# A change to a kernel

A Trainium2 kernel in Tile. Each change is traced through the code before it is run; then its result is given, and at the end why.

## The inputs

From the reference program:

~~~python
D_MODEL = 1024
BATCH = 1
SEQ = 512
DEPTH = 1
HEAD_DIM = 64
FOX_HEADS = 8
NSA_HEADS = 8
NSA_KV_HEADS = 2
CMP_BLOCK = 32
CMP_STRIDE = 16
CMP_HIDDEN = 256
SLC_BLOCK = 64
SLC_TOPK = 16
WINDOW = 512
Q_BLOCK = 128
N_GROUPS = 4
EXPERTS_PER_GROUP = 4
N_EXPERTS = N_GROUPS * EXPERTS_PER_GROUP
TOP_K_IN_GROUP = 2
D_EXPERT = 512
RMS_EPS = 1e-6
NEG_INF = -1e30
FORCE_SCORE = 1e4
FOX_W = FOX_HEADS * HEAD_DIM
NSA_W = NSA_HEADS * HEAD_DIM
NSA_KV_W = NSA_KV_HEADS * HEAD_DIM
IN_COLS = (FOX_W, FOX_W, FOX_W, FOX_HEADS,
           NSA_W, NSA_KV_W, NSA_KV_W, NSA_KV_W, NSA_KV_W, NSA_KV_W, NSA_KV_W, 3 * NSA_HEADS,
           D_MODEL, D_MODEL)
D_IN = sum(IN_COLS)
A_HEADS = 8
A_HEAD_DIM = 64
A_WIDTH = A_HEADS * A_HEAD_DIM
DECAY_LORA = 64
ICLR_LORA = 64
DECAY_SCALE = 0.6065306597
GN_EPS = 64e-5
B_HEADS = 8
QK_NOPE_DIM = 64
QK_ROPE_DIM = 32
V_HEAD_DIM = 64
Q_LORA_RANK = 256
KV_LORA_RANK = 128
B_WIDTH = B_HEADS * V_HEAD_DIM
ROPE_THETA = 10000.0
NORM_EPS = 1e-6
def setup_inputs(seed=0):
    out = dict(first_inputs(seed))
    for name, value in second_inputs(seed + 1).items():
        if name != "x":
            out[name + "_2"] = value
    return out
def setup_inputs(seed=0):
    import zlib
    import numpy as np
    out = dict(_drawn_inputs(seed))
    spreads = {}
    factors = {'fox_q_g': 6.794,
     'fox_k_g': 3.632,
     'nsa_q_g': 7.496,
     'nsa_k_g': 5.155,
     'b_router': 8.0,
     'b_gate_2': 23.002,
     'k_k_2': 47.704,
     'gn_bias_2': 57.281,
     'g_q_2': 8.0,
     'g_kv_2': 6.847,
     'w0_2': 3.307,
     'w_decay_up_2': 5.807,
     'w_iclr_up_2': 2.775,
     'k_a_2': 8.0,
     'gn_gain_2': 8.0}
    for name, (base, spread) in spreads.items():
        noise = np.random.default_rng([zlib.crc32(name.encode()), seed]).standard_normal(out[name].shape)
        drawn = base * np.exp(spread * noise) if base else spread * noise
        out[name] = __import__('jax').numpy.asarray(drawn.astype(out[name].dtype))
    for name, factor in factors.items():
        out[name] = (out[name] * factor).astype(out[name].dtype)
    return out
~~~

## The kernel

This version passes the check below. Parts that the changes do not touch are left out, as marked.

~~~python
import math
from contextlib import ExitStack
import numpy as np
import concourse.bass as bass
import concourse.tile as tile
from concourse import mybir
from concourse._compat import with_exitstack
FT = mybir.dt.float32
FR = mybir.dt.float32r
F16 = mybir.dt.float16
BF = mybir.dt.bfloat16
I32 = mybir.dt.int32
AF = mybir.ActivationFunctionType
OP = mybir.AluOpType
# ... lines 15 to 17 left out
S = 512
D = 1024
NT = 4
BIG = 1e30
PSC = 1024.0
NS = 96
RA = 20
RB = 9
LA, LH, CX, GE = (4,6,3,2)
YB = 2
EM = {mybir.EngineType.PE, mybir.EngineType.DVE, mybir.EngineType.Activation}
# ... lines 29 to 32 left out
class Ctx:
    def __init__(self, tc, es):
        self.tc, self.nc, self.es = tc, tc.nc, es
        self.cst = es.enter_context(tc.tile_pool(name="cst", bufs=1))
        self.sm = None
        self.turn, self.share = 0, SHARE
        self.cv = {}
        self.ps = es.enter_context(tc.tile_pool(name="ps", bufs=1, space=PSUM))
        self.dram = es.enter_context(tc.tile_pool(name="dr", bufs=1, space=DRAM))
        self.wp = None
    def bank(self, tag, shape, dt=FT):
        bufs = {"mm": 2, "s": 2, "pt": 2, "pv": 1, "x": 1}[tag]
        return self.ps.tile(shape, dt, name=tag, tag=tag, bufs=bufs)
    def small(self, es, name, side=None):
        self.sm = es.enter_context(self.tc.tile_pool(name=name, bufs=2, side=side, reuse_waits="tile"))
    def open_weights(self, es, raw, parts):
        self.wp = es.enter_context(self.tc.tile_pool(name="wp", bufs=1, reuse_waits="tile"))
        self.raw_bufs, self.part_bufs = raw, parts
    def rsqrt(self, v, shape, mul, eps, name):
        nc = self.nc
        t = self.sm.tile(shape, FT, name="rs_t")
        h = self.sm.tile(shape, FT, name="rs_h")
        a = self.sm.tile(shape, FT, name="rs_a")
        y = self.sm.tile(shape, FT, name=name + "_y", bufs=1)
        nc.vector.tensor_scalar(t, v, mul, eps, op0=OP.mult, op1=OP.add)
        nc.vector.tensor_scalar(h, t, -0.5, None, op0=OP.mult)
        yi = y.bitcast(I32)
        nc.vector.tensor_scalar(yi, t.bitcast(I32), 1, None, op0=OP.logical_shift_right)
        nc.vector.tensor_scalar(yi, yi, -1, 0x5F3759DF, op0=OP.mult, op1=OP.add)
        for _ in range(3):
            if shape[-1] == 1:
                nc.vector.scalar_tensor_tensor(a, y, y, h, op0=OP.mult, op1=OP.mult)
            else:
                nc.vector.tensor_mul(a, y, y)
                nc.vector.tensor_mul(a, a, h)
            nc.vector.scalar_tensor_tensor(y, a, 1.5, y, op0=OP.add, op1=OP.mult)
        return y
    def split(self, hi, lo, src, scale=1.0):
        nc = self.nc
        nc.scalar.activation(hi, src, AF.Copy, scale=scale)
        if isinstance(scale, float) and scale == 1.0:
            nc.vector.tensor_sub(lo, src, hi.bitcast(FT))
        else:
            nc.vector.scalar_tensor_tensor(lo, src, scale, hi.bitcast(FT), op0=OP.mult, op1=OP.subtract)
# ... lines 77 to 98 left out
    def linear(self, xh, xl, w, c0, n, emit):
        loads, products = self.linear_steps(xh, xl, w, c0, n, emit)
        for _, f in loads + products:
            f()
    def linear_steps(self, xh, xl, w, c0, n, emit, raws=()):
        K = w.shape[0]
        g = 4 if n <= 256 else 2
        ws, bank = [], {}
        def load(k0):
            ws.extend(self.weight_piece(w[k0:k0 + 128 * g, c0:c0 + n].rearrange("(k p) n -> p k n", p=128), [g, n],
                                        raws[k0 // (128 * g)] if raws else None))
        def product(i, k):
            if k == 0:
                bank[0] = self.bank("mm", [128, 512])[:, :n]
            ts = slice(128 * i, 128 * i + 128)
            h, l = (x[k] if isinstance(x, list) else x[:, k] for x in ((xh, xl) if xl is not None else xh()))
            self.mm3(bank[0], h[:, ts], l[:, ts], *ws[k], k == 0, k == K // 128 - 1)
# ... lines 116 to 119 left out
    def channel_steps(self, xh, xl, w, c0, n, emit):
        K = w.shape[0]
        ws, bank = [], {}
        def load(k0):
            ws.extend(self.weight_piece(w[k0:k0 + 512, c0:c0 + n].rearrange("(k p) n -> p k n", p=128), [4, n]))
        def product(a, k):
            if k == 0:
                bank[0] = self.bank("mm", [128, S])
            h, l = (x[k] if isinstance(x, list) else x[:, k] for x in ((xh, xl) if xl is not None else xh()))
            self.mm3(bank[0], *(x[:, 128 * a:128 * a + 128] for x in ws[k]), h, l, k == 0, k == K // 128 - 1)
# ... lines 130 to 133 left out
    def merge_channels(self, room, x, w, gd, md, mh, ml):
        nc = self.nc
        for c0 in range(0, D, 256):
            g, m = {}, {}
            for a in range(c0 // 128, c0 // 128 + 2):
                g[a], m[a] = (room() for _ in range(2))
                nc.sync.dma_start(g[a], gd[128 * a:128 * a + 128])
                nc.sync.dma_start(m[a], md[128 * a:128 * a + 128])
            def emit(a, ps, g=g, m=m):
                nc.vector.scalar_tensor_tensor(g[a], g[a], 1.0, ps, op0=OP.add, op1=OP.mult)
                nc.vector.tensor_add(m[a], m[a], g[a])
                self.split(mh[:, a], ml[:, a], m[a], 0.5)
            loads, products = self.channel_steps(*x, w, c0, 256, emit)
            for _, f in loads + products:
                f()
    def silu2_to_dram(self, pool, dst, scale=lambda i: 0.5):
        def emit(i, ps):
            sg = pool.tile([128, 512], FT, name="sg", bufs=4)
            n = ps.shape[1]
            self.nc.scalar.activation(sg[:, :n], ps, AF.Tanh, scale=scale(i))
# ... lines 154 to 156 left out
    def token_T(self, o, hi, lo, *tiles):
        nc = self.nc
        for i in tiles or range(NT):
# ... lines 160 to 162 left out
            ts = slice(128 * i, 128 * i + 128)
            nc.scalar.activation(hi[:, :, ts], pt, AF.Copy)
            for k in range(4):
                nc.vector.tensor_sub(lo[k][:, ts], pt[:, k], hi[:, k, ts].bitcast(FT))
    def merge(self, pool, tag, bufs, x, w, gd, md, mix, mh, ml):
        nc = self.nc
        late = []
        for c0 in (0, 512):
            g = [pool.tile([128, 512], FT, name="g", tag=tag, bufs=bufs) for _ in range(NT)]
# ... lines 172 to 175 left out
            def turn(i, k0, m):
                pt = self.bank("pt", [128, 4, 128])
                for k in range(4):
                    nc.tensor.transpose(pt[:, k], m[:, 128 * k:128 * k + 128], self.ident)
                ts = slice(128 * i, 128 * i + 128)
                self.split(mh[:, k0:k0 + 4, ts], ml[:, k0:k0 + 4, ts], pt, 0.5)
            def emit(i, ps, c0=c0, g=g, m=m):
                nc.vector.scalar_tensor_tensor(g[i], g[i], 1.0, ps, op0=OP.add, op1=OP.mult)
                nc.vector.tensor_add(m[i], m[i], g[i])
                late.append(lambda: turn(i, c0 // 128, m[i]))
            loads, products = self.linear_steps(x, None, w, c0, 512, emit)
            for _, f in loads:
                f()
            for n, (_, f) in enumerate(products):
                if n % 4 == 1 and len(late) > 1:
                    late.pop(0)()
# ... lines 192 to 209 stand in the diff
                pt = self.bank("pt", [128, 4, 128])
                for k in range(4):
# ... lines 212 to 229 stand in the diff
        for i in range(NT):
            self.nc.tensor.matmul(ps[:n, 128 * i:128 * i + 128], self.r[:, i:i + 1].to_broadcast([128, n]), self.ident,
                                  start=True, stop=True)
        self.nc.scalar.activation(t, ps[:n], AF.Copy)
    def constants(self):
        nc, cst = self.nc, self.cst
        relf = self.sm.tile([128, 128], FT, name="relf", bufs=1)
        nc.gpsimd.iota(relf, pattern=[[-1, 128]], base=0, channel_multiplier=1, allow_small_or_imprecise_dtypes=True)
        self.ident = cst.tile([128, 128], FT)
        nc.vector.tensor_scalar(self.ident, relf, 0.0, None, op0=OP.is_equal)
        self.identb = cst.tile([128, 128], BF)
        nc.vector.tensor_copy(self.identb, self.ident)
        self.maskb = cst.tile([128, 128], BF)
        nc.vector.tensor_scalar(self.maskb, relf, 0.0, BIG, op0=OP.is_lt, op1=OP.mult)
    def vectors(self, spec, bank="pt"):
        nc = self.nc
        total = sum(1 if dup else ap.shape[0] // 128 for _, ap, dup in spec)
# ... lines 247 to 263 left out
class Fill:
    def __init__(self, jobs, room):
        self.debt, groups = 0.0, []
        for name, (loads, products) in jobs.items():
            if loads or not groups:
                groups.append((loads, []))
            groups[-1][1].extend((name, *p) for p in products)
        self.steps = [(None, 0, f) for _, f in groups[0][0]]
        for n, (now, products) in enumerate(groups):
            loads = list(groups[n + 1][0]) if n + 1 < len(groups) else []
            left = room - sum(t for t, _ in now)
            every = max(1, len(products) // (len(loads) + 1))
            for k, s in enumerate(products):
                self.steps.append(s)
                if k % every == every - 1 and loads and loads[0][0] <= left:
                    left -= loads[0][0]
                    self.steps.append((None, 0, loads.pop(0)[1]))
            self.steps += [(None, 0, f) for _, f in loads]
    def pull(self, time):
        self.debt += time
        while self.steps and self.debt > 0:
            _, t, f = self.steps.pop(0)
            self.debt -= t
            f()
    def until(self, name):
        while any(s[0] == name or name is None for s in self.steps):
            self.steps.pop(0)[2]()
        self.debt = 0.0
class Attention:
    def __init__(self, c, pool):
        self.c, self.pool = c, pool
    def scaled(self, src, r):
        two = self.pool.tile([128, NT, 2, 64], FT, name="two", bufs=2)
        self.c.nc.vector.tensor_mul(two, src, r[:, :, :, None].to_broadcast([128, NT, 2, 64]))
        return two
    def twice(self, src, r):
        return self.scaled(src[:, :, None, :].to_broadcast([128, NT, 2, 64]), r.to_broadcast([128, NT, 2]))
    def turned(self, two):
        c, nc = self.c, self.c.nc
        pt = c.bank("x", [128, S])
        for i in range(NT):
            nc.tensor.transpose(pt[:, 128 * i:128 * i + 128], two[:, i].rearrange("p a b -> p (a b)"), c.ident)
        return pt
    def queries(self, two, gcol):
        c, nc = self.c, self.c.nc
        pt = self.turned(two)
# ... lines 310 to 317 left out
    def keys(self, two, gcol):
        c = self.c
        pt = self.turned(two)
        hi = self.pool.tile([128, S], FR, name="kh", bufs=2)
        lo = self.pool.tile([128, S], FR, name="kl", bufs=2)
# ... lines 323 to 335 left out
    def values(self, z, nh, pool, name):
        c, nc = self.c, self.c.nc
        mx = c.sm.tile([128, 1], FT, name="vmx")
        def first():
# ... lines 340 to 363 left out
        live = {}
# ... lines 365 to 381 left out
    def _scores(self, live, u, n, tiles):
# ... lines 383 to 386 left out
        spans, last = [], None
        for i in tiles:
# ... lines 389 to 396 left out
            if last is None:
                last = group()
            else:
                with tc.issue_after(last.ins):
                    last = group()
# ... lines 402 to 424 left out
    def _values(self, live, u, n, tiles, jobs):
        c, nc, tc = self.c, self.c.nc, self.c.tc
        _, v, done = jobs[n]
# ... lines 428 to 431 left out
        pv, last = live["pv"]
        for i in tiles:
# ... lines 434 to 441 left out
            if last is None:
                last = group()
            else:
                with tc.issue_after(last.ins):
                    last = group()
# ... lines 447 to 461 left out
def first_mixer(c, I, at, hh, hl):
# ... lines 463 to 466 left out
    startup.enter_context(tc.manual_schedule(engines={mybir.EngineType.PE, mybir.EngineType.DVE, mybir.EngineType.Activation}))
    c.constants()
    def big(name, tag):
        return at.tile([128, NT, 512], FT, name=name, tag=tag, bufs=1)
# ... lines 471 to 479 left out
    x, xgs, scr = [x[i // 2][:, i % 2] for i in range(4)], [x[3][:, i] for i in range(2)], x[2][:, 1]
# ... lines 481 to 484 left out
    raws = [c.wp.tile([128, 4, 256], FT, name="raw", bufs=c.raw_bufs) for _ in range(2)]
# ... lines 486 to 489 left out
    steps = [c.linear_steps(hh, hl, w_in, 2056 + a, 256, lambda i, ps, a=a: nc.scalar.activation(
# ... lines 491 to 493 left out
    gain = c.sm.tile([128, 8], FT, name="gcol", bufs=1)
    nc.vector.tensor_copy(gain, pt[:, :8])
    ms = c.sm.tile([128, NT], FT, name="ms")
    def load(j):
        steps[j // 2][0][j % 2][1]()
    def products(a, i, k0):
        for _, f in steps[a][1][8 * i + k0:8 * i + k0 + 4]:
            f()
    def turn(i, q):
        pt = c.bank("pt", [128, 4, 128])
        for k in range(4):
            nc.tensor.transpose(pt[:, k], x[i][:, 512 * q + 128 * k:512 * q + 128 * k + 128], c.ident)
        nc.vector.tensor_mul(xgs[i % 2][:, 512 * q:512 * q + 512].rearrange("p (k n) -> p k n", k=4), pt,
                             gain[:, 4 * q:4 * q + 4, None].to_broadcast([128, 4, 128]))
    def halves(i, q):
        ts = slice(128 * i, 128 * i + 128)
# ... lines 510 to 512 left out
        nc.scalar.activation(scr, x[i], AF.Square, accum_out=ms[:, i:i + 1])
# ... lines 514 to 557 left out
    qs, two, fx = [], {}, {}
# ... lines 559 to 565 left out
    def fox(h):
        def scale():
            if h % 2 == 0:
                two["q"] = A.scaled(z["zq"][:, :, 64 * h:64 * h + 128].rearrange("p i (a d) -> p i a d", a=2),
                                    fx["q"][:, :, h:h + 2])
            two["k"] = A.twice(z["zk"][:, :, 64 * h:64 * h + 64], fx["k"][:, :, h:h + 1])
# ... lines 572 to 585 left out
        row.append(at.tile([128, S], FT, name="t", bufs=2))
# ... lines 587 to 590 left out
        nc.scalar.activation(sg, sg, AF.Tanh, scale=0.5)
# ... lines 592 to 597 left out
    def turn(i):
        if i == 0:
            ot.extend(at.tile([128, 4, S], FR, name="oah", tag=t, bufs=1) for t in ("kv", "b2"))
        c.token_T(z["zq"], ot[0], [ot[1][:, k] for k in range(4)], i)
# ... lines 602 to 616 left out
    late = []
# ... lines 618 to 643 left out
    nc.scalar.activation(gt, gt, AF.Exp, scale=-1.0)
# ... lines 645 to 651 left out
    nc.scalar.activation(sp, sp, AF.Exp, scale=-1.0)
# ... lines 653 to 663 left out
    with tc.manual_schedule(engines={mybir.EngineType.PE}):
# ... lines 665 to 703 left out
    ps = c.bank("x", [128, 512])
# ... lines 705 to 710 left out
    hid = c.sm.tile([64, 256], FT, name="hid", bufs=1)
# ... lines 712 to 714 left out
    nc.vector.tensor_scalar(hid, hid, 0.044715, 1.0, op0=OP.mult, op1=OP.add)
    nc.vector.tensor_mul(hid, hid, x)
    nc.scalar.activation(hid, hid, AF.Tanh, scale=math.sqrt(2.0 / math.pi))
    nc.vector.tensor_scalar(x, x, 0.5, None, op0=OP.mult)
    nc.vector.scalar_tensor_tensor(hid, hid, 1.0, x, op0=OP.add, op1=OP.mult)
# ... lines 720 to 724 left out
class Nsa:
    def __init__(self, c, at):
        self.c, self.at = c, at
# ... lines 728 to 736 left out
        self.late = c.sm.tile([128, NT, 32], FT, name="late", bufs=1)
        nc.vector.tensor_scalar(self.late, self.dist, 0.0, BIG, op0=OP.is_lt, op1=OP.mult)
# ... lines 739 to 750 left out
        c, nc, at = self.c, self.c.nc, self.at
# ... lines 752 to 757 left out
        ps = c.bank("x", [128, 512])
# ... lines 759 to 770 left out
    def values(self, I, A, kv, fill):
        c, nc, at = self.c, self.c.nc, self.at
        hid = c.sm.tile([128, 2, 64], FT, name="hidh")
# ... lines 774 to 789 left out
        c, nc, at = self.c, self.c.nc, self.at
# ... lines 791 to 807 left out
    def jobs(self, A, out):
        c, nc, at = self.c, self.c.nc, self.at
# ... lines 810 to 816 left out
        def job(h, b):
            g, r = h // 4, h % 4
            def scale():
                if g == b == 0:
                    two["q"] = queries(r)
                if r == 0:
                    two["k"] = keys(g, b)
            def turn():
                if g == b == 0:
                    self.Q[r], self.Q[r + 4] = A.queries(two["q"], c.cv["nsa_q"])
# ... lines 827 to 847 left out
    def compressed(self, g):
        c, nc, at = self.c, self.c.nc, self.at
# ... lines 850 to 858 left out
        def softmax():
# ... lines 860 to 872 left out
            rs = v["rs"] = c.sm.tile([128, NT, 4], FT, name="cs")
# ... lines 874 to 877 left out
        def turn():
            p = v["st"][:, 1]
            v["p"] = at.tile([128, 2, S], FR, name="pc", tag="vfh", bufs=1)
            pt = c.bank("x", [128, S])
            for i in range(NT):
                nc.tensor.transpose(pt[:, 128 * i:128 * i + 128], p[:, 128 * i:128 * i + 128], c.ident)
            c.split(v["p"][:, 0], v["p"][:, 1], pt)
        def values(i):
            ph, pl = v["p"][:, 0], v["p"][:, 1]
            ts = slice(128 * i, 128 * i + 128)
# ... lines 888 to 891 left out
            nc.vector.tensor_mul(tmp, pv, v["rs"][:, i, :, None].to_broadcast([128, 4, 64]))
# ... lines 893 to 895 left out
def out_proj(c, I, mh, ml, x1, x2d, after):
    nc = c.nc
    late = []
    for q in range(2):
        def emit(i, ps, q=q):
# ... lines 901 to 905 left out
        loads, products = c.linear_steps(mh, ml, I["w_out"][0], 512 * q, 512, emit)
        for _, f in loads:
            f()
        for n, (_, f) in enumerate(products):
# ... lines 910 to 914 left out
def route(c, I, mh, ml, x2d, td, xp, keep):
    nc, tc, sm = c.nc, c.tc, c.sm
    x1 = [xp.tile([128, D], FT, name="x1", bufs=4) for _ in range(NT)]
    grow = xp.tile([128, D], FT, name="grow")
# ... lines 919 to 939 left out
    slots = keep.tile([128, NS], BF, name="slots")
    nc.gpsimd.iota(slots, pattern=[[1, NS]], base=1, channel_multiplier=0, allow_small_or_imprecise_dtypes=True)
# ... lines 942 to 948 left out
    ms = sm.tile([128, 2, NT], FT, name="msf")
    r, xgs = {}, {}
    def norm(a, b):
        nc.vector.tensor_add(ms[:, 0, a:b], ms[:, 0, a:b], ms[:, 1, a:b])
        rs = c.rsqrt(ms[:, 0, a:b], [128, b - a], 1.0 / D, 1e-6, f"rf{a}")
# ... lines 954 to 962 left out
    def after(i, q):
        x = x1[i][:, 512 * q:512 * q + 512]
        xg = xgs[q] = xp.tile([128, 512], FT, name="xg", bufs=2)
        nc.vector.tensor_mul(xg, x, grow[:, 512 * q:512 * q + 512])
        th, tl = (xp.tile([128, 4, 128], FR, name=n, bufs=2) for n in ("th", "tl"))
        def turn():
            pt = c.bank("pt", [128, 4, 128])
            for k in range(4):
                nc.tensor.transpose(pt[:, k], xg[:, 128 * k:128 * k + 128], c.ident)
            c.split(th, tl, pt)
            nc.scalar.activation(c.bank("x", [128, 512]), x, AF.Square, accum_out=ms[:, q, i:i + 1])
            if q and i:
                norm(i if i > 1 else 0, i + 1)
# ... lines 976 to 1014 left out
    last = None
    for i in range(NT + 1):
# ... lines 1017 to 1022 left out
        if last is None:
            last = group()
        else:
            with tc.issue_after(last.ins):
                last = group()
# ... lines 1028 to 1056 left out
    def slot_map(ranks, auxs, b):
        P = []
        for i in range(NT):
            p = sm.tile([128, NS], BF, name="P", bufs=8)
            if b:
                sh = sm.tile([128, 1], FT, name="sh", bufs=4)
                nc.vector.tensor_scalar(sh, ranks(i), -float(NS * b), None, op0=OP.add)
# ... lines 1064 to 1066 left out
            P.append(p)
        def rest():
            ps = c.bank("x", [NS, 5])
            for i in range(NT):
                nc.tensor.matmul(ps, P[i], auxs(i), start=i == 0, stop=i == NT - 1)
            ix = sm.tile([NS, 1], FT, name="slx")
            nc.vector.tensor_reduce(ix, ps[:, :2], axis=AX.X, op=OP.add)
            to = sm.tile([NS, 1], I32, name="slt", bufs=8)
            nc.vector.tensor_scalar(to, ix, 4096.0, None, op0=OP.add)
            wt = sm.tile([NS, 1], FT, name="slw", bufs=8)
            nc.vector.tensor_reduce(wt, ps[:, 2:], axis=AX.X, op=OP.add)
            return to, wt
        return P, rest
    return R, aux, cnt, slot_map
def experts(c, I, td, x2d, pools, R, aux, cnt, slot_map):
    nc, tc = c.nc, c.tc
    mo, raws = pools
    def room(name="xe", **kw):
        xe = mo.tile([NS, D], FT, name=name, **kw)
        nc.gpsimd.memset(xe, 0.0)
        return xe
    def gather(to, xe):
        nc.gpsimd.indirect_dma_start(out=xe, out_offset=None, in_=td, in_offset=bass.IndirectOffsetOnAxis(ap=to, axis=0),
                                     bounds_check=S - 1, oob_is_err=False)
        return xe
    def parts(raw):
        wh = mo.tile([128, 1024], FR, name="wh", bufs=PB)
        wl = mo.tile([128, 1024], FR, name="wl", bufs=PB)
        c.split(wh, wl, raw)
        return wh, wl
    def load(w, n, k, m=None, queue=nc.sync):
        if m is None:
            r = mo.tile([128, 1024], FT, name="rawo", tag="y", bufs=YB)
        else:
            r = (raws if m < RA else mo).tile([128, 1024], FT, name="rawe", bufs=RA if m < RA else RB)
# ... lines 1102 to 1107 left out
    def channels(xe):
        xh = mo.tile([128, 8, NS], FR, name="xh", bufs=1)
        xl = mo.tile([128, 8, NS], FR, name="xl", bufs=1)
        xk = xe.rearrange("n (k p a) -> n k a p", a=2, p=128)
        for q in range(2):
            pt = c.bank("pt", [128, 4, NS])
            for k in range(4):
                nc.tensor.transpose(pt[:, k], xk[:, 2 * q + k // 2, k % 2], c.ident[:NS, :NS])
            c.split(xh[:, 4 * q:4 * q + 4], xl[:, 4 * q:4 * q + 4], pt)
        return xh, xl
    def up(x, p, k, wh, wl):
        for a in range(2):
            ws = slice(512 * a, 512 * a + 512)
            c.mm3(p, x[0][:, 2 * k + a], x[1][:, 2 * k + a], wh[:, ws], wl[:, ws], k + a == 0, k == 3 and a == 1)
    def hidden(p):
        hid = mo.tile([NS, 512], FT, name="hid", bufs=2)
        nc.scalar.activation(hid, p[0], AF.Silu)
        nc.vector.tensor_mul(hid, hid, p[1])
        return hid
    def hidden_channels(hid):
        pt = c.bank("pv", [128, 4, NS])
        for k in range(4):
            nc.tensor.transpose(pt[:, k], hid[:, 128 * k:128 * k + 128], c.ident[:NS, :NS])
        hh = mo.tile([128, 4, NS], FR, name="hh", bufs=2)
        hl = mo.tile([128, 4, NS], FR, name="hl", bufs=2)
        c.split(hh, hl, pt)
        return hh, hl
    def down(h, p, k, wh, wl):
        for a in range(2):
            ws = slice(512 * a, 512 * a + 512)
            c.mm3(p[a], h[0][:, k], h[1][:, k], wh[:, ws], wl[:, ws], k == 0, k == 3)
    def result(p, to, wt):
        y = mo.tile([NS, D], FT, name="y", bufs=YB)
        nc.scalar.activation(y[:, :512], p[0], AF.Copy, scale=wt)
# ... lines 1142 to 1147 stand in the diff
    pieces = []
    for e in range(17):
        pieces += [(e, n, k) for n in range(2) for k in range(4)] if e < 16 else []
        pieces += [(e - 1, 2, k) for k in range(4)] if e else []
    loaded, split = [], []
    def fetch(n, queue=nc.sync):
        while len(loaded) < min(n, len(pieces)):
            e, m, k = pieces[len(loaded)]
            loaded.append(load(w[m][e], m, k, len(loaded) % (RA + RB), queue))
    def ahead(n):
        while len(split) < min(n, len(pieces)):
            split.append(parts(loaded[len(split)]))
            fetch(len(split) + RA + RB)
    def slot(e):
        return slot_map(lambda i: R[:, i, e:e + 1], lambda i: aux[:, i, e], 0)
    fetch(RA + 6)
# ... lines 1164 to 1167 left out
    at, xe = {}, {}
    rooms = [room(f"xe{a}", bufs=1) for a in range(GE)]
    with tc.manual_schedule(engines={mybir.EngineType.Pool}):
        fetch(RA + 6, nc.gpsimd)
        for e in range(GE):
            at[e] = slot(e)[1]()
            xe[e] = gather(at[e][0], rooms[e])
            if not e:
                fetch(RA + 9, nc.gpsimd)
        fetch(RA + RB, nc.gpsimd)
        most = nc.values_load(cnti[0:1, 0:1], min_val=0, max_val=S)
    with tc.If(most > NS, preferred_fallthrough_block=False):
# ... lines 1180 to 1185 left out
        with tc.For_i(0, 16, 1) as e:
            ev = bass.ds(e, 1)
            r1 = mo.tile([128, NT], FT, name="r1", bufs=1)
            a1 = mo.tile([128, NT, 5], BF, name="a1", bufs=1)
            nc.sync.dma_start(r1, rd[ev].rearrange("e p i -> (e p) i"))
            nc.sync.dma_start(a1.rearrange("p i a -> p (i a)"), ad[ev].rearrange("e p a -> (e p) a"))
            for b in range(1, -(-S // NS)):
                to, wt = slot_map(lambda i: r1[:, i:i + 1], lambda i: a1[:, i], b)[1]()
                we = [v[ev].rearrange("e a b -> (e a) b") for v in w]
                x, p, pd = channels(gather(to, room(tag="y", bufs=YB))), banks("mm"), banks("s")
                for n in range(3):
                    ks = [parts(load(we[n], n, k)) for k in range(4)]
                    if n == 2:
                        h = hidden_channels(hidden(p))
                    for k in range(4):
                        up(x, p[n], k, *ks[k]) if n < 2 else down(h, pd, k, *ks[k])
# ... lines 1202 to 1208 stand in the diff
                p = banks("mm")
            if n < 2:
                up(x[0], p[n], k, *split[j])
            else:
                if k == 0:
                    pd = banks("s" if e < 15 else "mm")
                down(h[e], pd, k, *split[j])
            for m, f in late:
# ... lines 1217 to 1232 stand in the diff
                if e < 15:
# ... lines 1234 to 1263 stand in the diff
    c.open_weights(left, 2, 9)
    c.hp = left.enter_context(tc.tile_pool(name="hp", bufs=1, reuse_waits="tile"))
    hh = c.hp.tile([128, 8, S], FR, name="hh", tag="f16", bufs=2)
    hl = c.hp.tile([128, 8, S], FR, name="hl", tag="f16", bufs=2)
    td = c.dram.tile([S, D], FT, name="td")
    with tc.manual_schedule(engines={mybir.EngineType.PE}):
        with ExitStack() as es:
            c.small(es, "sm1")
            at = es.enter_context(tc.tile_pool(name="at", bufs=1, reuse_waits="tile"))
            mh, ml = first_mixer(c, I, at, hh, hl)
        right = ExitStack()
        rw = right.enter_context(tc.tile_pool(name="rw", bufs=1, side="right", reuse_waits="tile"))
        c.small(right, "sm2", "right")
        with tc.tile_pool(name="xr", bufs=1, side="right", reuse_waits="tile") as xp:
            routed = route(c, I, mh, ml, x2d, td, xp, rw)
    left.close()
    with tc.tile_pool(name="mo", bufs=1, reuse_waits="tile") as mo:
        early = experts(c, I, td, x2d, (mo, rw), *routed)
    return early, right
# ... lines 1283 to 1285 left out
def linear_T(c, uh, ul, piece, n, ps):
    for k in range(8):
        c.mm3(ps[:n], *piece[k], uh[:, k], ul[:, k], k == 0, k == 7)
class Rwkv:
    def __init__(self, c, I, rk, pr):
        self.c, self.I, self.rk, self.pr = c, I, rk, pr
# ... lines 1292 to 1303 left out
        for h in range(2):
            hs = slice(64 * h, 64 * h + 64)
# ... lines 1306 to 1309 left out
    def prepare(self, uh, ul, fill, rate):
        c, nc, I, rk, pr = self.c, self.c.nc, self.I, self.rk, self.pr
# ... lines 1312 to 1318 left out
        f = self.shifted(uh, ul, 12, "f_v")
# ... lines 1320 to 1324 left out
        nc.scalar.activation(tw[:64], th, AF.Copy)
        nc.vector.tensor_sub(tw[64:], th, tw[:64].bitcast(FT))
        nc.scalar.activation(ta[64:], f[64:], AF.Copy)
        nc.vector.tensor_sub(ta[:64], f[64:], ta[64:].bitcast(FT))
        ups = []
        for name, th_, tl_ in (("w_decay_up_2", "C", "P"), ("w_iclr_up_2", "kr", "f_k")):
# ... lines 1331 to 1335 left out
            c.split(wh, wl, raw[:, 0])
            ups.append((wh, wl))
        half = rk.tile([128, 8], FT, name="half")
        nc.vector.tensor_scalar(half[:, :4], c.cv["w0"], 0.5, None, op0=OP.mult)
        nc.vector.tensor_scalar(half[:, 4:], c.cv["a0"], 0.5, None, op0=OP.mult)
        self.sig = []
        sw = rk.tile([128, 4, S], FT, name="sw")
        for p in range(4):
            ws = slice(128 * p, 128 * p + 128)
# ... lines 1345 to 1358 left out
        ps = c.bank("mm", [128, 512])
        linear_T(c, uh, ul, piece, 128, ps)
        f = self.pr.tile([128, S], FT, name=name, bufs=1)
        nc.scalar.activation(f, ps, AF.Copy, scale=self.mu1[:, j:j + 1])
# ... lines 1363 to 1414 left out
        self.P, self.Pm, self.iP = self.T("P"), self.T("Pm"), self.T("iP")
        nc.scalar.activation(self.P, C, AF.Exp, scale=-KAPPA)
        nc.scalar.activation(self.iP, C, AF.Exp, scale=KAPPA)
        nc.scalar.activation(self.Pm, sw, AF.Exp, scale=-KAPPA)
# ... lines 1419 to 1429 left out
        ps = c.bank("s", [128, S])
        nc.tensor.matmul(ps, self.ones2, sq, start=True, stop=True)
        nc.vector.tensor_scalar(sq, ps, 1e-24, None, op0=OP.max)
        nc.scalar.activation(sq, sq, AF.Ln, scale=float(2 ** 20))
        nc.scalar.activation(sq, sq, AF.Exp, scale=-0.5)
# ... lines 1435 to 1455 left out
        ps = c.bank("s", [128, S])
        nc.tensor.matmul(ps, self.ones2, self.fr, start=True, stop=True)
# ... lines 1458 to 1461 left out
    def turn(self, p):
        c, nc, rk = self.c, self.c.nc, self.rk
        BK = rk.tile([128, NC, 128], FT, name="BK", bufs=2)
        for q in range(2):
            pt = c.bank("pt", [128, 4, 128])
            for j in range(4):
                t0 = CH * (4 * q + j)
                nc.tensor.transpose(pt[:64, j], self.fv[:, t0:t0 + CH], c.ident)
            nc.scalar.activation(self.UV[64:, 4 * q:4 * q + 4, 2 * p:2 * p + 2].rearrange("p c h v -> p c (h v)"),
                                 pt[:64], AF.Copy)
        for q in range(2):
            pt = c.bank("pt", [128, 4, 128])
            for j in range(4):
                nc.tensor.transpose(pt[:, j], self.H[:, 4 * q + j].rearrange("p a b -> p (a b)"), c.ident)
            nc.scalar.activation(BK[:, 4 * q:4 * q + 4], pt, AF.Copy)
        nc.sync.dma_start(self.BKd[p], BK)
    def blocks(self, p, q):
# ... lines 1479 to 1483 left out
        qs = slice(4 * q, 4 * q + 4)
# ... lines 1485 to 1559 left out
    def chain(self, fill, rate, zad):
# ... lines 1561 to 1582 left out
        for cc in range(NC):
# ... lines 1584 to 1628 left out
            last = None
            for own in (False, True) if cc else (True,):
                for p in range(4):
                    for h in range(2):
                        hs = slice(64 * h, 64 * h + 64)
                        l, r = (self.UV[:, cc, 2 * p + h], Gm[:, p, h]) if own else (st[hs, p], self.GR[p][hs, cc, 1])
                        with ExitStack() as es:
                            if last is not None:
                                es.enter_context(c.tc.issue_after(last.ins))
                            last = nc.tensor.matmul(py[hs, p], l, r, start=not cc or (p == 0 and not own),
# ... lines 1639 to 1647 left out
    def finish(self, a, yT, v, zad, yt):
        c, nc, rk = self.c, self.c.nc, self.rk
        ts = slice(256 * a, 256 * a + 256)
# ... lines 1651 to 1654 left out
        nc.scalar.activation(v, v, AF.Exp, scale=-0.5)
# ... lines 1656 to 1662 left out
def trig(c, I, pool):
# ... lines 1664 to 1696 left out
    def turn():
        pt = c.bank("mm", [128, S])
        for i in range(NT):
            nc.tensor.transpose(pt[:, 128 * i:128 * i + 128], cs[:, i], c.ident)
        qs = -1.0 / math.sqrt(96.0)
        csq = pool.tile([128, S], FT, name="sg", bufs=2)
        nc.gpsimd.memset(csq[:64], qs)
        nc.scalar.activation(csq[64:], pt[64:], AF.Copy, scale=qs)
        c.csqd = c.dram.tile([128, S], FT, name="csqd")
        nc.sync.dma_start(c.csqd, csq)
    return turn
def mla(c, I, ml, zc, zbd, od, fill, rate):
# ... lines 1709 to 1743 left out
    for k, (g, dst) in enumerate(((c.cv["g_q"][:, :1], (cq[:, 0, 0], cq[:, 1, 0])), (c.cv["g_q"][:, 1:], (cq[:, 0, 1], cq[:, 1, 1])),
# ... lines 1745 to 1748 left out
        c.split(*dst, pt, g)
# ... lines 1750 to 1757 left out
    for k in range(2):
        c.split(wqh[:, k], wql[:, k], wq[:, k])
# ... lines 1760 to 1763 left out
    for a in range(2):
        c.split(wkh[:, a], wkl[:, a], wkv[:, :, a])
    v = ml.tile([128, NT, 512], FT, name="v", tag="e8", bufs=3)
    for i in range(NT):
        ts = slice(128 * i, 128 * i + 128)
        fill.pull(2.5)
        ps = c.bank("pt", [128, 512])
        c.mm3(ps, ckv[:, 0, ts], ckv[:, 1, ts], wkh[:, 1].rearrange("p h n -> p (h n)"),
              wkl[:, 1].rearrange("p h n -> p (h n)"), True, True)
        nc.scalar.activation(v[:, i], ps, AF.Copy)
# ... lines 1774 to 1781 left out
    def keys(h):
# ... lines 1783 to 1785 left out
        for a in range(2):
            kh, kl = K[(h + a) % 4]
            c.split(kh[:64], kl[:64], pk[64 * a:64 * a + 64])
    def job(h):
# ... lines 1790 to 1797 left out
        def prep():
# ... lines 1799 to 1805 left out
            c.split(qh, ql, qf[h])
# ... lines 1807 to 1812 left out
            nc.vector.tensor_mul(oh, oh, z[:, :, 64 * h:64 * h + 64])
        return (none, queries, prep), lambda: (vh, vl, h), done
    A.run([job(h) for h in range(8)], fill, rate)
    fill.until("z256")
    nc.sync.dma_start(od.rearrange("(i p) n -> p i n", p=128), o)
def second_block(c, I, x2d, early, right, out):
    nc, tc = c.nc, c.tc
    w_in = I["w_in_2"]
    left = ExitStack()
    c.open_weights(left, 2, 9)
    c.hp = left.enter_context(tc.tile_pool(name="hp2", bufs=1, reuse_waits="tile"))
    c.small(left, "sm3")
    c2 = left.enter_context(tc.tile_pool(name="c2", bufs=1, reuse_waits="tile"))
# ... lines 1826 to 1836 stand in the diff
    gd = c.dram.tile([D, S], FT, name="gd2")
    md = c.dram.tile([D, S], FT, name="md2")
    od = c.dram.tile([S, 512], FT, name="od")
    def z_a(p):
        ws, bank = [], {}
        def load(k0):
            ws.extend(c.weight_piece(w_in[512 * k0:512 * k0 + 512, 1664 + 128 * p:1792 + 128 * p].rearrange(
                "(k p) n -> p k n", p=128), [4, 128]))
        def product(k):
            if k == 0:
                bank[0] = c.bank("mm", [128, 512])
            c.mm3(bank[0], *ws[k], uh[:, k], ul[:, k], k == 0, k == 7)
            if k == 7:
                z = zs[:, p]
                nc.scalar.activation(z, bank[0], AF.Copy)
                c.silu2_to_dram(c2, lambda i: zad[p])(0, z)
        return [(1, lambda k=k: load(k)) for k in range(2)], [(0.64, lambda k=k: product(k)) for k in range(8)]
    def z_b(c0):
        return c.linear_steps(uh, ul, w_in, 2592 + c0, 256, c.silu2_to_dram(c2, lambda i:
                              zbd[128 * i:128 * i + 128, c0:c0 + 256]))
    def opened(a, ps):
        sg = c2.tile([128, S], FT, name="sg", bufs=4)
        nc.scalar.activation(sg, ps, AF.Tanh, scale=0.5, bias=c.cv["b_gate"][:, a:a + 1])
        return sg
    def gate(c0):
        return c.channel_steps(uh, ul, w_in[:, 3104:4128], c0, 256, lambda a, ps: nc.sync.dma_start(
            gd[128 * a:128 * a + 128], opened(a, ps)))
    with tc.tile_pool(name="ml", bufs=1, reuse_waits="tile") as ml, tc.manual_schedule(engines={mybir.EngineType.PE}):
        fill = Fill({f"z{c0}": z_b(c0) for c0 in (0, 256)} | {f"g{c0}": gate(c0) for c0 in range(0, D, 256)}, c.part_bufs)
        mla(c, I, ml, zc, zbd, od, fill, lambda u: 1.06)
    with tc.tile_pool(name="rk", bufs=1, reuse_waits="tile") as rk, ExitStack() as es:
        with tc.tile_pool(name="pr", bufs=1, side="right", reuse_waits="tile") as pr:
            W = Rwkv(c, I, rk, pr)
            W.prepare(uh, ul, fill, 12.5)
            W.alloc()
            W.pairs(uh, ul, fill, (2.0, 2.9))
            fill.until(None)
        pr = es.enter_context(tc.tile_pool(name="ob", bufs=1, side="right", reuse_waits="tile"))
# ... lines 1875 to 1878 left out
        def turn(i):
            if i == 0:
                ot.extend(pr.tile([128, 4, S], FR, name=n) for n in ("oh", "ol"))
            pt = c.bank(("pv", "x")[i % 2], [128, 4, 128])
            for k in range(4):
                nc.tensor.transpose(pt[:, k], od2[i // 2][:, i % 2, 128 * k:128 * k + 128], c.ident)
            js = slice(128 * i, 128 * i + 128)
            c.split(ot[0][:, :, js], ot[1][:, :, js], pt)
        def up(c0):
# ... lines 1888 to 1891 left out
            return {f"b{c0}": c.channel_steps(uh, ul, w_in[:, 4128:], c0, 256,
                                              lambda a, ps: m.update({a: opened(D // 128 + a, ps)})),
# ... lines 1894 to 1896 left out
        with tc.manual_schedule(engines={mybir.EngineType.PE}):
            load(0)
            jobs = {"z0": z_a(0), "z1": z_a(1), "t0": ([], [(1.0, lambda: turn(0)), (1.0, lambda: turn(1)), (0.0, lambda: load(1))]),
                    "z2": z_a(2), "z3": z_a(3), "t1": ([], [(1.0, lambda: turn(2)), (1.0, lambda: turn(3))])}
            for c0 in range(0, D, 256):
# ... lines 1902 to 1908 left out
    with tc.tile_pool(name="fin", bufs=1, reuse_waits="tile") as fin:
        mh, ml_ = (fin.tile([128, 8, S], FR, name=n) for n in ("mh", "ml"))
        c.merge_channels(lambda: fin.tile([128, S], FT, name="mg", bufs=8), (yt[:, 0], yt[:, 1]), I["w_out_a_2"], gd, md, mh, ml_)
        grow = fin.tile([128, D], FT, name="grow2")
        nc.sync.dma_start(grow, I["g_post_2"][None, :].to_broadcast([128, D]))
        fm = [fin.tile([128, D], FT, name="fm", bufs=4) for _ in range(NT)]
        ss = fin.tile([128, NT, 2], FT, name="fss")
        def emit(i, ps, c0):
            nc.vector.tensor_mul(fm[i][:, c0:c0 + 512], ps, grow[:, c0:c0 + 512])
            scr = fin.tile([128, 512], FT, name="fscr", bufs=2)
# ... lines 1919 to 1940 left out
def kernel_body(ctx, tc, I, out):
    c = Ctx(tc, ctx)
    x2d = c.dram.tile([S, D], FT, name="x2d")
# ... lines 1944 to 1958 left out
~~~

## The check

Each version is built for the chip and then run in the instruction-level simulator with its race detector on. The run must end, and the outputs must be finite and agree with the reference within bounds. A version can fail by a data race, a semaphore race, a deadlock, NaN or inf, wrong values, a read of memory that it has not written, or a refusal by the build. The simulator fills memory that was never written with NaN and refuses most reads of bytes that still belong to an earlier tile. Tile gives a tile its slot at its first write; tiles of one tag take their slots in the order in which the code first writes them, while other ready work may be reordered; a deadlock over slots is found when the kernel is built.

## Change 1, to the kernel above

~~~diff
--- before.py
+++ after.py
@@ -192,18 +192,23 @@
                 f()
         for f in late:
             f()
-    def turned(self, x, get, gain, xgs, scr, hi, lo, steps, first=0):
+    def turned(self, x, get, gain, xgs, scr, hi, lo, steps, last):
         nc = self.nc
         loads, products = steps
-        for _, f in loads[:first]:
-            f()
-        grow = gain()
-        def ready(i):
+        rs = {}
+        def squares(i):
             get(i)
-            ms = self.sm.tile([128, 1], FT, name="ms")
-            nc.scalar.activation(scr, x[i], AF.Square, accum_out=ms)
-            r = self.rsqrt(ms, [128, 1], 1.0 / D, 1e-6, f"rx{i}")
-            nc.vector.scalar_tensor_tensor(xgs[i % 2], x[i], r, grow, op0=OP.mult, op1=OP.mult)
+            ms = rs[i] = self.sm.tile([128, 2], FT, name="ms")
+            for q in range(2):
+                qs = slice(512 * q, 512 * q + 512)
+                nc.scalar.activation(scr[:, qs], x[i][:, qs], AF.Square, accum_out=ms[:, q:q + 1])
+        def scale(i):
+            ms = rs.pop(i)
+            nc.vector.tensor_add(ms[:, :1], ms[:, :1], ms[:, 1:])
+            r = self.rsqrt(ms[:, :1], [128, 1], 1.0 / D, 1e-6, f"rx{i}")
+            for q in range(2):
+                qs = slice(512 * q, 512 * q + 512)
+                nc.vector.scalar_tensor_tensor(xgs[i % 2][:, qs], x[i][:, qs], r, gain[:, qs], op0=OP.mult, op1=OP.mult)
         def turn(i):
             ts = slice(128 * i, 128 * i + 128)
             for q in range(2):
@@ -212,18 +217,29 @@
                     o = 512 * q + 128 * k
                     nc.tensor.transpose(pt[:, k], xgs[i % 2][:, o:o + 128], self.ident)
                 self.split(hi[:, 4 * q:4 * q + 4, ts], lo[:, 4 * q:4 * q + 4, ts], pt)
-        ready(0)
-        ready(1)
-        for _, f in loads[first:]:
+        def half(n):
+            for _, f in products[4 * n:4 * n + 4]:
+                f()
+        for _, f in loads[:2]:
             f()
+        last()
+        squares(0)
+        scale(0)
+        squares(1)
+        loads[2][1]()
+        turn(0)
+        scale(1)
+        squares(2)
+        loads[3][1]()
         for i in range(NT):
-            turn(i)
+            half(2 * i)
+            if i + 1 < NT:
+                turn(i + 1)
+            half(2 * i + 1)
             if i + 2 < NT:
-                ready(i + 2)
-            for _, f in products[8 * i - 8:8 * i] if i else ():
-                f()
-        for _, f in products[-8:]:
-            f()
+                scale(i + 2)
+            if i + 3 < NT:
+                squares(i + 3)
     def r_row(self, t, bank="pt"):
         n = t.shape[0]
         ps = self.bank(bank, [128, S])
@@ -1142,6 +1158,11 @@
         nc.scalar.activation(y[:, 512:], p[1], AF.Copy, scale=wt)
         nc.gpsimd.indirect_dma_start(out=x2d, out_offset=bass.IndirectOffsetOnAxis(ap=to, axis=0), in_=y, in_offset=None,
                                      bounds_check=S - 1, oob_is_err=False, compute_op=OP.add)
+    ys = {}
+    def results(e, p):
+        ys[e] = [raws.tile([NS, D], FR, name="rawe", bufs=RA) for _ in range(2)]
+        for q in range(2):
+            c.split(*(y[:, 512 * q:512 * q + 512] for y in ys[e]), p[q], at[e][1])
     def banks(tag):
         return [c.bank(tag, [NS, 512]) for _ in range(2)]
     w = [I[n][0] for n in ("w_gate", "w_up", "w_down")]
@@ -1202,7 +1223,7 @@
                 result(pd, to, wt)
     with tc.manual_schedule(engines=EM):
         ahead(PB - 1)
-        x, hid, h, rest, late = {0: channels(xe[0])}, {}, {}, None, []
+        x, hid, h, rest, late, Ps = {0: channels(xe[0])}, {}, {}, None, [], {}
         for j, (e, n, k) in enumerate(pieces):
             ahead(j + LA)
             if (n, k) == (0, 0):
@@ -1217,16 +1238,15 @@
                 if m == j:
                     f()
             if (n, k) == (0, 1) and e + GE < 16:
-                P, rest = slot(e + GE)
+                Ps[e + GE], rest = slot(e + GE)
             if (n, k) == (1, 0) and e + GE < 16:
                 at[e + GE] = rest()
                 xe[e + GE] = gather(at[e + GE][0], rooms[e % GE])
-            if (e, n, k) == (15, 0, 2):
+            if (e, n) == (15, 0) and k in (1, 2):
                 ps = c.bank("x", [NS, S])
                 for i in range(NT):
-                    nc.tensor.matmul(ps[:, 128 * i:128 * i + 128], P[i], c.identb, start=True, stop=True)
-                PT = raws.tile([NS, S], FR, name="rawe", bufs=RA)
-                nc.scalar.activation(PT, ps, AF.Copy)
+                    nc.tensor.matmul(ps[:, 128 * i:128 * i + 128], Ps[13 + k][i], c.identb, start=True, stop=True)
+                nc.scalar.activation(PT[:, k - 1], ps, AF.Copy)
             if (n, k) == (1, 3):
                 hid[e] = hidden(p)
                 late.append((j + (LH if e < 15 else 2), lambda e=e: h.update({e: hidden_channels(hid[e])})))
@@ -1234,30 +1254,34 @@
                     late.append((j + (CX if e else 0), lambda e=e: x.update({0: channels(xe[e + 1])})))
                     if not e:
                         late[-1][1]()
-            if (n, k) == (2, 3) and e < 15:
-                result(pd, *at[e])
-        yh, yl = (raws.tile([NS, D], FR, name="rawe", bufs=RA) for _ in range(2))
-        for q in range(2):
-            c.split(yh[:, 512 * q:512 * q + 512], yl[:, 512 * q:512 * q + 512], pd[q], at[15][1])
+            if (n, k) == (2, 3):
+                if e < 14:
+                    result(pd, *at[e])
+                if e == 13:
+                    grow = raws.tile([128, D], FT, name="rawe", bufs=RA)
+                    ws = [raws.tile([128, 2, 416], FT, name="rawe", bufs=RA) for _ in range(4)]
+                    PT = raws.tile([NS, 2, S], FR, name="rawe", bufs=RA)
+                    xt = [raws.tile([128, D], FT, name="rawe", bufs=RA) for _ in range(NT)]
+                    scr = raws.tile([128, D], FT, name="rawe", bufs=RA)
+                    for a in range(4):
+                        nc.sync.dma_start(ws[a], I["w_in_2"][256 * a:256 * a + 256, 2176:2592].rearrange(
+                            "(k p) n -> p k n", p=128))
+                    nc.sync.dma_start(grow, I["g_pre_2"][None, :].to_broadcast([128, D]))
+                    for i in range(NT):
+                        nc.sync.dma_start(xt[i], x2d[128 * i:128 * i + 128])
+                if e == 14:
+                    results(e, pd)
     def combine(i):
+        ts = slice(128 * i, 128 * i + 128)
         for q in range(2):
             ps = c.bank("s", [128, 512])
             qs = slice(512 * q, 512 * q + 512)
-            nc.tensor.matmul(ps, PT[:, 128 * i:128 * i + 128], yh[:, qs], start=True, stop=False)
-            nc.tensor.matmul(ps, PT[:, 128 * i:128 * i + 128], yl[:, qs], start=False, stop=True)
-            nc.vector.tensor_add(x[i][:, qs], x[i][:, qs], ps)
-        nc.gpsimd.dma_start(x2d[128 * i:128 * i + 128], x[i])
-    grow = raws.tile([128, D], FT, name="rawe", bufs=RA)
-    nc.gpsimd.dma_start(grow, I["g_pre_2"][None, :].to_broadcast([128, D]))
-    ws = [raws.tile([128, 2, 416], FT, name="rawe", bufs=RA) for _ in range(4)]
-    x = [raws.tile([128, D], FT, name="rawe", bufs=RA) for _ in range(NT)]
-    with tc.manual_schedule(engines={mybir.EngineType.SP}):
-        for a, k in ((False, 0), (False, 1), (True, 0), (True, 1), (False, 2), (True, 2), (False, 3), (True, 3)):
-            if a:
-                nc.sync.dma_start(x[k], x2d[128 * k:128 * k + 128])
-            else:
-                nc.sync.dma_start(ws[k], I["w_in_2"][256 * k:256 * k + 256, 2176:2592].rearrange("(k p) n -> p k n", p=128))
-    return x, combine, grow, raws.tile([128, D], FT, name="rawe", bufs=RA), ws
+            for e in (14, 15):
+                for y in ys[e]:
+                    nc.tensor.matmul(ps, PT[:, e - 14, ts], y[:, qs], start=y is ys[14][0], stop=y is ys[15][1])
+            nc.vector.tensor_add(xt[i][:, qs], xt[i][:, qs], ps)
+        nc.gpsimd.dma_start(x2d[128 * i:128 * i + 128], xt[i])
+    return xt, combine, grow, scr, ws, lambda: results(15, pd)
 def first_block(c, I, x2d):
     nc, tc = c.nc, c.tc
     left = ExitStack()
@@ -1826,11 +1850,11 @@
     uh = c.hp.tile([128, 8, S], FR, name="uh", tag="f16", bufs=2)
     ul = c.hp.tile([128, 8, S], FR, name="ul", tag="f16", bufs=2)
     zc = c2.tile([128, NT, 416], FT, name="zc")
-    with tc.tile_pool(name="xp2", bufs=1, reuse_waits="tile") as xp, tc.manual_schedule(engines={mybir.EngineType.PE}):
-        x, get, grow, scr, ws = early
-        c.turned(x, get, lambda: grow, [xp.tile([128, D], FT, name="xg", bufs=2) for _ in range(2)], scr, uh, ul,
+    with tc.tile_pool(name="xp2", bufs=1, reuse_waits="tile") as xp, tc.manual_schedule(engines=EM):
+        x, get, grow, scr, ws, last = early
+        c.turned(x, get, grow, [xp.tile([128, D], FT, name="xg", bufs=2) for _ in range(2)], scr, uh, ul,
                  c.linear_steps(uh, ul, w_in, 2176, 416, lambda i, ps: nc.scalar.activation(zc[:, i], ps, AF.Copy), ws),
-                 2)
+                 last)
     right.close()
     zad = c.dram.tile([4, 128, S], FT, name="zad")
     zbd = c.dram.tile([S, 512], FT, name="zbd")
~~~

### Trace

1. Hunks in order.
 - `turned`: now takes `last`; squares run in two 512-column halves into `ms` [128,2]; scaling is split the same way; the order of loads, squares, turns and products is explicit.
 - `results(e, p)`: two FR tiles [NS, D] of tag `rawe` in `raws`, filled by `c.split` from PSUM with the per-row weight.
 - Loop head: adds a dict `Ps`; slots are kept per expert.
 - PT: [NS, 2, S], written at (15,0,1) and (15,0,2) through bank "x".
 - Loop tail: scatter only for e < 14; at e == 13 `grow`, four `ws`, `PT`, four `xt` and `scr` are made and nine DMAs issued on SP; e == 14 calls `results`.
 - `combine`: four matmuls per half into "s", adding into `xt`.
 - `second_block`: manual order now covers PE, DVE and Activation.

2. Piece numbers. e=0 gives 8 pieces; e=1..15 give 12 each; e=16 gives 4: 8 + 180 + 4 = 192. The e=14 round starts at 8 + 12·13 = 164, with (13,2,0..3) at 172..175. The e=15 round starts at 176: (15,0,k) at 176..179, (15,1,k) at 180..183, (14,2,k) at 184..187; (15,2,k) at 188..191.

3. Where raw pieces live. `load(w[m][e], m, k, len(loaded) % (RA + RB), queue)` uses modulus 29, and `(raws if m < RA else mo)` sends remainders 0..19 to `raws`. 174 = 6·29, so pieces 174..191 have remainders 0..17 and all 18 lie in `raws`, tag `rawe`, 20 slots. The previous turn, 145..164, was also in `raws`. `ahead` calls `fetch(len(split) + RA + RB)`, so everything is fetched once 163 pieces are split, which is at j = 159. All 18 loads therefore stand before the new tiles in code order.

4. Does a new tile find a slot at e == 13? At j = 175, `ahead(j + LA)` with LA = 4 has split 0..178. Unsplit in `raws`: 179..191, 13 tiles. Seven slots are free or become free from work already in the stream. In written order the DMAs at that point write `ws[0..3]`, `grow`, `xt[0..3]`: nine slots. `ws` and `grow` take five, `xt[0]` and `xt[1]` the other two; `xt[2]` and `xt[3]` need two more releases. SP is not blocking ACT here: splits of 179 (j = 176) and 180 (j = 177) on ACT and DVE supply them. The `xt` reads also wait for the scatter of expert 13, issued just before by `result(pd, *at[e])`. That much closes.

5. Next is the first write of PT. `if (e, n) == (15, 0) and k in (1, 2)` is first true at k = 1, j = 177. In that iteration `ahead(181)` runs first, so pieces up to 180 are split. Pieces 181..191 are still unsplit: 11 tiles holding 11 slots. `ws` (4), `grow` (1), `xt` (4) hold nine. 11 + 9 = 20 = RA. The write `nc.scalar.activation(PT[:, k - 1], ps, AF.Copy)` needs a 21st.

6. Could any of the 20 be released without ACT passing PT? `ws` is read only by the weight loads in `turned`, `grow` only in `scale`, `xt` in `squares`, `scale` and `combine`; all stand after the expert loop. Pieces 181..191 are released by `parts`, whose `c.split` begins with `nc.scalar.activation(hi, src, AF.Copy, scale=scale)` on ACT. The split of 181 is made by `ahead(182)` at j = 178, after PT in the code. The loop stands under `tc.manual_schedule(engines=EM)`, and EM contains `Activation`, so ACT keeps that order; the Trainium skill's PSUM page likewise calls the ACT queue strict FIFO. So PT waits for the slot of piece 181, and the split of 181 waits behind PT.

7. Could PT take its slot ahead of an `xt` tile? `PT = raws.tile(...)` is called before `xt`, but a slot is given at the first write, and those of one tag come in code order: `xt[3]` at j = 175, PT at j = 177. So PT stays tenth of the new tiles. Could `ahead(PB - 1)` have put the splits further ahead? PB is left out, but `len(split)` after it only matters if PB - 1 exceeds 181, which would mean over 180 slots each of `wh` and `wl` at 4 KiB per partition; that cannot fit in SBUF. The loop itself is printed whole and holds no other `ahead`.

8. Cross-check against the version before: PT was the only new `rawe` tile inside the loop before its end, written at (15,0,2), j = 178, with pieces 182..191 live: 10 + 1 = 11 of 20. The order was fine there, and the count agrees with it passing.

9. Remaining places. `P` has bufs=8, and `Ps[14]` and `Ps[15]` are the last two slot maps, 4 + 4 tiles, with no later allocation: they fit. `ys` tiles are FR, made by `c.split` and used as matmul operands with 96 partitions on both sides; `scale` is an AP, so `split` takes its `scalar_tensor_tensor` branch. These are legal.

10. PSUM: `pd` of expert 15 holds both "mm" banks until `last()` reads them, which precedes `half(0)`, the first "mm" product in `turned`. `combine` runs in "s" inside `squares(0)`, after `last()` writes `ys[15]`. The flags `start=y is ys[14][0]`, `stop=y is ys[15][1]` make one group of four products, so the Trainium skill's rule that the first matmul of a group clears the bits is kept.

11. In `turned`, `xgs[i % 2]` is rescaled by `scale(i + 2)` after `turn(i)` in code order, and `ms` has two buffers with at most two live: i = 0: `scale(0)` pops before `squares(2)` asks for a third. No fault there.

12. Weighing: values and dataflow look consistent, but the tag `rawe` is one slot short at j = 177, on every schedule, because ACT's order is fixed. The forecast is a slot cycle found at build: PT's copy waits for piece 181's slot, whose release stands behind it on ACT.

Verdict before the run: it deadlocks (chance of passing: 6 in 100).

### Result

The version deadlocked.

~~~text
DeadlockException: Deadlock detected!
Tile x_10836 (needed by I-10837, InstMatmult from kernel.py::1248) is waiting for a slot of tag 'x' (without tag= or offset=, a tile's tag is its name) of pool 'ps' (bufs=1); all of that tag's slots are held by x_10820.
Tile rawe_10774 (needed by I-10825, InstActivation from kernel.py::1249) is waiting for a slot of tag 'rawe' (without tag= or offset=, a tile's tag is its name) of pool 'rw' (bufs=20); all of that tag's slots are held by rawe_10361, rawe_10373, rawe_10401, rawe_10419, rawe_10433, rawe_10462, rawe_10474, rawe_10486, rawe_10512, rawe_10524, rawe_10536, rawe_10769, rawe_10770, rawe_10771, rawe_10772, rawe_10773, rawe_10775, rawe_10776, rawe_10777, rawe_10778.
If the tiles on a line above must be live at the same time, raise bufs= for their tag or give some of them another tag.
  line 1979, in kernel: with tile.TileContext(nc) as tc:
~~~

## Trying a fix

Steps 5 and 6 found this fault. `rawe_10774` is PT; its 20 holders are eleven raw pieces, `rawe_10361` to `rawe_10536`, and the nine tiles from `rawe_10769`, PT excepted. The line for `x_10836` only follows. PT must be first written one piece later.

~~~diff
--- before.py
+++ after.py
@@ -1243,9 +1243,9 @@
                 at[e + GE] = rest()
                 xe[e + GE] = gather(at[e + GE][0], rooms[e % GE])
-            if (e, n) == (15, 0) and k in (1, 2):
+            if (e, n) == (15, 0) and k in (2, 3):
                 ps = c.bank("x", [NS, S])
                 for i in range(NT):
-                    nc.tensor.matmul(ps[:, 128 * i:128 * i + 128], Ps[13 + k][i], c.identb, start=True, stop=True)
-                nc.scalar.activation(PT[:, k - 1], ps, AF.Copy)
+                    nc.tensor.matmul(ps[:, 128 * i:128 * i + 128], Ps[12 + k][i], c.identb, start=True, stop=True)
+                nc.scalar.activation(PT[:, k - 2], ps, AF.Copy)
             if (n, k) == (1, 3):
                 hid[e] = hidden(p)
~~~

At j = 178 `ahead(182)` splits piece 181 before PT's copy, so ten pieces, nine loaded tiles and PT make exactly 20. At j = 187 one piece, those ten tiles and two of `ys[14]` need 13; the end needs 15. `Ps[12 + k]` still names experts 14 and 15. The margin at PT is zero, and the new order in `turned`, with its left-out helpers, could hide a second fault, but the printed counts fit. Chance of passing: 83 in 100.

The patched version passed the check.

The run confirms that ten pieces and ten new tiles fit at `j = 178`, and that no further fault of `turned` shows; the patched version was not run on a chip. The patch cures the slot cycle and gives up one piece of lead for PT. "PT must be first written one piece later" is too strict: a still later piece would serve as well and leave spare slots, where this patch leaves none, and the message names a larger `bufs` or another tag, where memory allows. The 15 for the end is a ceiling: `turned` runs `loads[:2]`, which read two of the `ws` tiles, before `last()` writes `ys[15]`.

## Why change 1 failed

A tile takes its slot at its first write, and a release that stands behind that write on the same ordered engine cannot supply it. The first half comes from the check's statement, the second from `manual_schedule(engines=EM)`, which fixes Activation's order. Before the change PT was the lone new `rawe` tile at piece 178, so slots were spare.

On a chip. The build stops while the instructions are being ordered, so no program exists and nothing reaches a chip.

The trace in hindsight. The forecast was right. Steps 5 and 6 decided it, and both hold on a recount, as do the piece numbers of step 2 and the count of step 8 for the earlier kernel.

The message settles the doubt of step 7: all four `xt` tiles are among the holders, so PT did not get in ahead of one. It also bears out step 4, since `xt[2]` and `xt[3]` found their slots. Steps 9 to 11 concern parts that the patched version keeps and passes with, apart from the piece at which each half of PT is written.

To carry over. When a change gives a rotating tag long-lived tiles in code with a fixed engine order, count the tag's live tiles at each first write from there on, and where no slot is free, check that the release it needs does not stand behind that write, on the same queue or through work that waits for the write.
